# A change to a kernel

A Trainium2 kernel in raw Bass for eight cores. Each change is traced through the code before it is run; then its result is given, and at the end why.

## The inputs

From the reference program:

~~~python
D_MODEL = 1024
BATCH = 8
SEQ = 4096
DEPTH = 1
MIX_WIDTH = D_MODEL
HG_HEADS = 4
HG_DK = 128
HG_DV = 128
HG_KEY_WIDTH = HG_HEADS * HG_DK
HG_VAL_WIDTH = HG_HEADS * HG_DV
HG_CHUNK = 64
ATT_HEADS = 8
ATT_KV_HEADS = 2
ATT_GROUP = ATT_HEADS // ATT_KV_HEADS
ATT_HD = 64
ATT_Q_WIDTH = ATT_HEADS * ATT_HD
ATT_KV_WIDTH = ATT_KV_HEADS * ATT_HD
WINDOW = 128
ATT_BLOCK = 128
HG_COLS = 2 * HG_KEY_WIDTH + 2 * HG_VAL_WIDTH
ATT_COLS = ATT_Q_WIDTH + 2 * ATT_KV_WIDTH
IN_COLS = HG_COLS + ATT_COLS
D_FF = 2816
CONV_W = 3
EPS = 1e-6
def setup_inputs(seed: int = 0) -> dict:
    key = jax.random.key(seed)
    ks = jax.random.split(key, 16)
    f32 = jnp.float32
    nrm = lambda k, shape, s: jax.random.normal(k, shape, f32) * s
    return {
        "x": jax.random.normal(ks[0], (BATCH, SEQ, D_MODEL), f32),
        "norm_mix_w": 1.0 + nrm(ks[1], (DEPTH, D_MODEL), 0.02),
        "w_in": nrm(ks[2], (DEPTH, D_MODEL, IN_COLS), D_MODEL ** -0.5),
        "b_attn": nrm(ks[3], (DEPTH, ATT_COLS), 0.02),
        "lb_logits": nrm(ks[4], (DEPTH + 1, HG_KEY_WIDTH), 0.1),
        "hg_norm_w": 1.0 + nrm(ks[5], (DEPTH, HG_DV), 0.02),
        "sinks": nrm(ks[6], (DEPTH, ATT_HEADS), 0.5),
        "w_out": nrm(ks[7], (DEPTH, MIX_WIDTH, D_MODEL), MIX_WIDTH ** -0.5),
        "norm_ffn_w": 1.0 + nrm(ks[8], (DEPTH, D_MODEL), 0.02),
        "w_gate": nrm(ks[9], (DEPTH, D_MODEL, D_FF), D_MODEL ** -0.5),
        "w_up": nrm(ks[10], (DEPTH, D_MODEL, D_FF), D_MODEL ** -0.5),
        "conv_w": nrm(ks[11], (DEPTH, CONV_W, D_FF), CONV_W ** -0.5),
        "conv_b": nrm(ks[12], (DEPTH, D_FF), 0.02),
        "w_down": nrm(ks[13], (DEPTH, D_FF, D_MODEL), D_FF ** -0.5),
        "final_norm_w": 1.0 + nrm(ks[14], (D_MODEL,), 0.02),
    }
~~~

## The kernel

This version passes the check below. Parts that the changes do not touch are left out, as marked.

~~~python
import os
from contextlib import ExitStack
import numpy as np
import concourse.bass as bass
import concourse.mybir as mybir
from concourse.bass_utils import run_bass_kernel_spmd
F32 = mybir.dt.float32
BF16 = mybir.dt.bfloat16
ALU = mybir.AluOpType
AF = mybir.ActivationFunctionType
P = 128
D = 1024
KC = 8
T = 512
NSUB = 4
SEQ = 4096
DFF = 2816
NFC = 22
INC = 2816
EPS = 1e-6
NW = 11
WSLOT = 2048
C_LBL = 0
C_HGW = 8
C_SINK = 9
C_BQ = 17
C_BK = 21
C_CW = 22
C_CB = 88
C_BV = 110
NCST = 238
def _tiles(specs):
    out, o = [], 0
    for (a, b) in specs:
        out.append((o, a, b))
        o += a * b
    return out
W_IN_FM = [512, 1024, 1536, 0]
W_IN_HI = 2048
W_IN_AKAV = 2560
W_IN_TILES = _tiles([(KC, 256)] * 8 + [(4, 512)] * 2 + [(KC, 256)])
W_OUT_TILES = _tiles([(4, 512)] * 4)
W_GU_TILES = _tiles([(KC, 256)] * 11)
W_DOWN_SPECS = [(nh, fg, 4 if fg < 5 else 2) for nh in range(2) for fg in range(6)]
W_DOWN_TILES = _tiles([(a, 512) for (_, _, a) in W_DOWN_SPECS])
DOWN_TILES = [(4, 0), (4, 4), (4, 8), (4, 12), (4, 16), (2, 20)]
NT = SEQ // T
SC_Q = 128 ** -0.5
N_DOWN = len(W_DOWN_TILES)
N_OUT = len(W_OUT_TILES)
N_GU = 2 * len(W_GU_TILES)
IN_CH = ["g0", "g1", "g2", "g3", "f0", "ak", "f1", "aq0", "f2", "aq1", "f3", "av", "aq2", "aq3",
         "q0", "q1", "q2", "q3", "hi0", "hi1", "hi2", "hi3"]
IN_W = [2, 3, 0, 10, 4, 1, 5, 6, 7, 8, 9]
IN_SEQ = IN_CH[:17] + ["T0"] + IN_CH[17:18] + ["T1"] + IN_CH[18:]
IN_BANKS = [(0, 2, 3, 6, 7)[i % 5] for i in range(14)] + [(0, 3)[i % 2] for i in range(10)]
N_IN = len(IN_CH)
def in_bank(name):
    return IN_BANKS[IN_SEQ.index(name)]
def last_in_bank(bank, end=len(IN_SEQ)):
    had = [IN_SEQ[i] for i in range(end) if IN_BANKS[i] == bank]
    return had[-1] if had else None
def in_tile(name):
    kind, i = name.rstrip("0123"), int(name[-1]) if name[-1].isdigit() else 0
    return {"f": 0, "g": 2, "aq": 4, "q": 6}[kind] + i // 2 if kind in ("f", "g", "aq", "q") else {"hi": 8, "ak": 10, "av": 10}[kind]
def w_base(t):
    return 0 if t == 0 else len(IN_W) + N_OUT + N_GU + (t - 1) * (len(IN_W) + N_DOWN + N_OUT + N_GU)
def w_in_at(t, tile):
    return w_base(t) + IN_W.index(tile)
def w_down_at(t, nh, ti):
    if t + 1 == NT:
        return w_base(NT) + nh * 6 + ti
    return w_base(t + 1) + len(IN_W) + nh * (6 + N_OUT) + ti
def w_out_at(t, i):
    return w_base(t) + len(IN_W) + (6 if t > 0 else 0) + i
def w_gu_at(t, g, up):
    return w_base(t) + len(IN_W) + (N_DOWN if t > 0 else 0) + N_OUT + 2 * g + up
def n_s(t, s):
    return 4 * t + s + 1
def n_in(t, name):
    return N_IN * t + IN_CH.index(name) + 1
def n_c(t, c):
    return NFC * t + c + 1
def n_kv(t, s, ci):
    return 8 * t + 2 * s + ci + 1
def n_u(t, s, kvh):
    return 8 * t + 2 * s + kvh + 1
def n_down(t, nh, pair, ti, si):
    return 48 * t + ((nh * 2 + pair) * 6 + ti) * 2 + si + 1
def n_dend(t, nh, pair, si):
    return n_down(t, nh, pair, 5, si) if (t, nh) != (NT - 1, 1) else n_down(t, nh, pair, 2 + 3 * si, 1)
def n_dadd(t, nh, pair, si):
    return 8 * t + (nh * 2 + pair) * 2 + si + 1
def blocks_of(t, s):
    return [(1, 1)] if t == 0 and s == 0 else [(0, s), (1, 1 + s)]
def input_stage(t):
    def ch(*names):
        for n in names:
            yield ("T", t, int(n[1])) if n[0] == "T" else ("in", t, n)
# ... lines 100 to 112 left out
    yield from ch("q2")
    yield ("sc", t, 1, 0)
    yield ("pv", t, 0, 1)
    yield from ch("T0")
    yield ("aT", t, 0)
    yield from ch("q3")
    yield ("sc", t, 1, 1)
    yield ("pv", t, 1, 0)
    yield from ch("T1", "hi0")
    yield ("sc", t, 2, 0)
    yield ("pv", t, 1, 1)
    yield from ch("hi1")
    yield ("aT", t, 1)
    yield ("sc", t, 2, 1)
    yield ("pv", t, 2, 0)
    yield from ch("hi2")
    yield ("sc", t, 3, 0)
    yield ("pv", t, 2, 1)
    yield from ch("hi3")
    yield ("aT", t, 2)
    yield ("sc", t, 3, 1)
    yield ("pv", t, 3, 0)
def down_groups(t):
    for nh in range(2):
        for pair in range(2):
            if (t, nh) == (NT - 1, 1):
                order = [(ti, si) for si in range(2) for ti in range(6)]
            else:
                order = [(ti, si) for ti in range(6) for si in range(2)]
            for ti, si in order:
                r = [("dn", t, nh, pair, ti, si)]
                if ti == 5:
                    r.append(("da", t, nh, pair, si))
                yield r
def mixer_stage(t):
    groups = down_groups(t - 1) if t > 0 else iter(())
    def dn(n):
        for _ in range(n):
            yield from next(groups, [])
    def at(kind, *which):
        yield (kind, t) + which
# ... lines 154 to 160 left out
    yield from at("kv", 0, 1)
    yield from dn(2)
    yield from at("o", 0)
    yield from dn(1)
    yield from at("one", 0)
    yield from dn(2)
    yield from at("mx", 0)
    yield from at("S", 1)
    yield from at("kv", 1, 0)
    yield from dn(2)
    yield from at("kv", 1, 1)
    yield from dn(1)
    yield from at("op", 0)
    yield from at("o", 1)
    yield from dn(1)
    yield from at("one", 1)
    yield from at("n2q", 0)
    yield from dn(2)
    yield from at("mx", 1)
    yield from at("n2s", 0)
    yield from at("S", 2)
    yield from at("kv", 2, 0)
    yield from dn(2)
    yield from at("n2b", 0)
    yield from at("kv", 2, 1)
    yield from dn(2)
    yield from at("o", 2)
    yield from dn(1)
    yield from at("one", 2)
    yield from dn(2)
    yield from at("mx", 2)
    yield from at("S", 3)
    yield from at("kv", 3, 0)
    yield from dn(2)
    yield from at("op", 1)
    yield from at("kv", 3, 1)
    yield from at("n2q", 1)
    yield from dn(2)
    yield from at("o", 3)
    yield from dn(1)
    yield from at("one", 3)
    yield from at("n2s", 1)
    yield from dn(2)
    yield from at("mx", 3)
    yield from dn(3)
    yield from at("n2b", 1)
    yield from dn(2)
    yield from at("op", 2)
    yield from at("n2q", 2)
    yield from dn(2)
    yield from at("op", 3)
    yield from at("n2s", 2)
    yield from at("n2q", 3)
    yield from dn(2)
    yield from at("n2b", 2)
# ... lines 216 to 220 left out
def ffn_stage(t):
    side = {}
    def put(rnd, *piece):
        side.setdefault(rnd, []).append(piece)
    for s in range(NSUB):
        if t > 0:
            put(2 * s, "fq", t - 1, s)
            put(2 * s + 1, "fs", t - 1, s)
            put(2 * s + 2, "st", t - 1, s)
        if t + 1 < NT:
            put(2 * s + 3, "x", t + 1, s)
            put(3 * s + 8, "n1q", t + 1, s)
            put(3 * s + 9, "n1s", t + 1, s)
            put(3 * s + 11, "n1b", t + 1, s)
# ... lines 235 to 243 left out
def plan():
    for s in range(NSUB + 2):
        if s < NSUB:
            yield ("n1q", 0, s)
        if 1 <= s <= NSUB:
            yield ("n1s", 0, s - 1)
            yield ("n1b", 0, s - 1)
    yield ("masks", 0)
    for t in range(NT):
        yield from input_stage(t)
        yield from mixer_stage(t)
        yield from ffn_stage(t)
    for r in down_groups(NT - 1):
        yield from r
        if r[-1][0] == "da" and r[-1][2] == 1:
            s = 2 * r[-1][3] + r[-1][4]
            yield ("fq", NT - 1, s)
            yield ("fs", NT - 1, s)
            yield ("st", NT - 1, s)
def build_nc():
    nc = bass.Bass("TRN2", target_bir_lowering=False)
    x_d = nc.dram_tensor("x", [SEQ, D], F32, kind="ExternalInput").ap()
    win_d = nc.dram_tensor("w_in", [P, KC * INC], F32, kind="ExternalInput").ap()
    wout_d = nc.dram_tensor("w_out", [P, KC * D], F32, kind="ExternalInput").ap()
    wg_d = nc.dram_tensor("w_gate", [P, KC * DFF], F32, kind="ExternalInput").ap()
    wu_d = nc.dram_tensor("w_up", [P, KC * DFF], F32, kind="ExternalInput").ap()
    wd_d = nc.dram_tensor("w_down", [P, NFC * D], F32, kind="ExternalInput").ap()
    nw_d = nc.dram_tensor("nw3", [P, 3, D], F32, kind="ExternalInput").ap()
    cst_d = nc.dram_tensor("cst", [P, NCST], F32, kind="ExternalInput").ap()
    out_d = nc.dram_tensor("out", [SEQ, D], F32, kind="ExternalOutput").ap()
    scr_cols = KC * INC + KC * D + 2 * KC * DFF + NFC * D
    scr_d = nc.dram_tensor("wscr", [P, scr_cols], BF16, kind="Internal").ap()
    stream = []
    copy_at, copies = {}, 0
    def stream_add(mat, src, tiles, ti):
        nonlocal copies
        o, a, b = tiles[ti]
        first = (mat, ti) not in copy_at
        if first:
            copy_at[mat, ti] = copies
            copies += a * b
        stream.append((src[:, o:o + a * b], a, b, copy_at[mat, ti], first))
# ... lines 286 to 303 left out
    for j, (_, _, _, at, first) in enumerate(stream):
# ... lines 305 to 308 left out
    with ExitStack() as es:
        def sb(name, shape, dt):
            return es.enter_context(nc.sbuf_tensor(name, shape, dt))
        def sem(name):
            return es.enter_context(nc.semaphore(name))
# ... lines 314 to 317 left out
        nw3 = sb("nw3s", [P, 3, D], F32)
# ... lines 319 to 321 left out
        ident = sb("ident", [P, P], BF16)
        ones = sb("ones", [P, P], BF16)
        scanmask = sb("scanmask", [P, T], F32)
        hmask = sb("hmask", [P, 4, P], F32)
        amask = sb("amask", [P, 2, 4, P], BF16)
        shared = sb("shared", [P, 8 * T + 4], F32)
        eb = sb("eb", [P, 4, T], F32)
        qtT = sb("qtT", [P, 4, T], BF16)
        ktT = sb("ktT", [P, 4, T], BF16)
# ... lines 331 to 336 left out
        sTm = [sb(f"sTm{i}", [P, 4, P], BF16) for i in range(2)]
# ... lines 338 to 343 left out
        PT = [sb(f"PT{i}", [P, 2, 512], BF16) for i in range(2)]
        den = sb("den", [P, 8], F32)
        oatt = sb("oatt", [P, 512], BF16)
        mixA = sb("mixA", [P, 4, T], BF16)
        carry = sb("carry", [P, NFC, 2], F32)
        actT = sb("actT", [P, NFC, T], BF16)
        ps_all = es.enter_context(nc.psum_tensor("ps", [P, 8, 512], F32))
        fA = [shared[:, i * T:(i + 1) * T] for i in range(4)]
        fB, fC = ([shared[:, (4 + 2 * n + i) * T:(5 + 2 * n + i) * T] for i in range(2)] for n in range(2))
        vT = shared[:, 0:4 * T].bitcast(BF16).rearrange("p (c t) -> p c t", t=T)
        Gb = [shared[:, 4 * T + i * (T + 2):4 * T + (i + 1) * (T + 2)] for i in range(2)]
        cA = [shared[:, 6 * T + 4 + i * T:6 * T + 4 + (i + 1) * T] for i in range(2)]
        mixH = uT[:, 0:4, :]
        slb = [rs, t1]
        ps = [ps_all[:, i, :] for i in range(8)]
        def psb(i):
            return ps[i].bitcast(BF16).rearrange("p (c t) -> p c t", t=P)
        def heads(ap):
            return ap.rearrange("p (h t) -> p h t", t=P)
        lb, oml = cns[:, 0:4], cns[:, 4:8]
        esink, bq8, tmp4 = cns[:, 12:20], cns[:, 20:24], cns[:, 24:28]
        lnoml, nhalf = cns[:, 28:32], cns[:, 32:33]
        hgw = cst[:, C_HGW:C_HGW + 1]
        bk = cst[:, C_BK:C_BK + 1]
        convw = cst[:, C_CW:C_CW + 66].rearrange("p (c j) -> p c j", j=3)
        convb = cst[:, C_CB:C_CB + NFC]
        bv = cst[:, C_BV:C_BV + 128].rearrange("p (a d) -> p a d", d=64)
        d_cst, d_nw = sem("d_cst"), sem("d_nw")
        d_x = [[sem(f"d_x{b}{s}") for s in range(NSUB)] for b in range(2)]
        d_x0 = [sem(f"d_xf{s}") for s in range(NSUB)]
        d_ol = [sem(f"d_ol{s}") for s in range(NSUB)]
# ... lines 375 to 384 left out
        a_fA, a_fB, a_fC, a_fX, a_eb = sem("a_fA"), sem("a_fB"), sem("a_fC"), sem("a_fX"), sem("a_eb")
        a_gs, a_ktok = sem("a_gs"), sem("a_ktok")
        a_aq, a_vt, a_ak, a_akc = sem("a_aq"), sem("a_vt"), sem("a_ak"), sem("a_akc")
        a_Sbf, a_osq, a_rl, a_rs = sem("a_Sbf"), sem("a_osq"), sem("a_rl"), sem("a_rs")
        a_P, a_mxb, a_G, a_sl = sem("a_P"), sem("a_mxb"), sem("a_G"), sem("a_sl")
        v_c0, v_cst, v_mask = sem("v_c0"), sem("v_cst"), sem("v_mask")
        v_n1, v_n2, v_fin = sem("v_n1"), sem("v_n2"), sem("v_fin")
        v_fC, v_fD, v_fB, v_kt = sem("v_fC"), sem("v_fD"), sem("v_fB"), sem("v_kt")
        v_q, v_va = sem("v_q"), sem("v_va")
        v_sT, v_st, v_S, v_t1, v_mx = sem("v_sT"), sem("v_st"), sem("v_S"), sem("v_t1"), sem("v_mx")
        v_P, v_den, v_rec, v_oa = sem("v_P"), sem("v_den"), sem("v_rec"), sem("v_oa")
        v_down, v_op, v_c1, v_c2, v_act = sem("v_down"), sem("v_op"), sem("v_c1"), sem("v_c2"), sem("v_act")
        g_ms, g_id, g_cst, g_am, g_e1, g_r1 = sem("g_ms"), sem("g_id"), sem("g_cst"), sem("g_am"), sem("g_e1"), sem("g_r1")
        g_e2, g_r2, g_ef, g_rf = sem("g_e2"), sem("g_r2"), sem("g_ef"), sem("g_rf")
        g_h, g_ca, g_va0 = sem("g_h"), sem("g_ca"), sem("g_va0")
        done_with = {}
        for t in range(NT):
            for name in IN_CH:
# ... lines 403 to 412 left out
        def read_out(t, name):
            kind, i = name.rstrip("0123"), int(name[-1]) if name[-1].isdigit() else 3
            if kind == "ak":
                return a_ak, t + 1
            if kind == "T":
                return a_ktok, 2 * t + i + 1
            return {"f": a_fA, "av": v_va, "aq": a_aq, "q": v_q, "g": a_gs, "hi": a_vt}[kind], n_s(t, i)
        def bank_free(t, name):
            i = IN_SEQ.index(name)
            prev = last_in_bank(IN_BANKS[i], i)
            if prev:
                return read_out(t, prev)
            if i == 0 or t == 0:
                return None
            return [None, (a_G, n_c(t - 1, 20)), (v_act, n_c(t - 1, 20)), (a_G, n_c(t - 1, 21)), (v_act, n_c(t - 1, 21))][i]
        def score_bank(kvh):
            return (4, 6)[kvh]
        def pv_bank(kvh):
            return (2, 1)[kvh]
        def gu_banks(c):
            return ((6, 7), (4, 5), (2, 3))[c % 3]
        def casts_until(step):
            kind, t = step[0], step[1]
            if kind == "in":
                return w_in_at(t, in_tile(step[2])) + NW
            if kind == "dn" and t == 0 and step[2] == 0 and step[3] == 1 and step[5] == 0:
                return w_down_at(t, 1, step[4]) + 1
            if kind == "op" and t == 0:
                return w_out_at(t, 0) + NW
            if kind == "gu" and step[2] % 2 == 0:
                return w_gu_at(t, step[2] // 2, 0) + NW
            return 0
        def wtile(j):
            _, a, b, _, _ = stream[j]
            return wsl[j % NW][:, 0:a * b].rearrange("p (a b) -> p a b", b=b)
        def landing(j):
            if stream[j][4]:
                return d_wc[j % NW], 16 * wb_with[j]
            return d_w[j % NW], 16 * (j // NW + 1 - wb_with[j])
        def cols(s):
            return slice(s * P, (s + 1) * P)
        block = es.enter_context(nc.Block())
        @block.tensor
        def _(e):
            landed = set()
            def weights(j):
                if j not in landed:
                    landed.add(j)
                    e.wait_ge(*landing(j))
                return wtile(j)
            def norm_T(src, bank, done):
                pv = psb(bank)
                for c in range(KC):
                    i = e.transpose(out=pv[:, c, :], in_=src[:, c * P:(c + 1) * P], identity=ident[:])
                i.then_inc(done, 1)
            for step in plan():
# ... lines 469 to 636 left out
                elif kind == "gu":
# ... lines 638 to 646 left out
                        if t > 0:
                            e.wait_ge(v_down, n_dadd(t - 1, 1, 1, 1))
                    else:
                        e.wait_ge(a_G, n_c(t, c - 3))
                    for up, bank in ((0, bg), (1, bu)):
                        if c >= 3 and up:
                            e.wait_ge(v_act, n_c(t, c - 3))
# ... lines 654 to 658 left out
        def _(e):
            def square(xin, ub, n, done):
                e.activation(out=ub[:], in_=xin, func=AF.Square, accum_out=stat[:, n:n + 1]).then_inc(done, 1)
# ... lines 662 to 666 left out
            for step in plan():
# ... lines 668 to 684 left out
                elif kind == "in":
                    name = step[2]
                    src = ps[in_bank(name)]
                    ch = name.rstrip("0123")
                    h = int(name[-1]) if name[-1].isdigit() else 0
                    if ch == "f":
                        b = h % 2
                        e.wait_ge(p_in, n_in(t, name))
                        e.activation(out=fA[h], in_=src, func=AF.Exp, scale=-1.0).then_inc(a_fA, 1)
                        if h >= 2:
                            e.wait_ge(v_kt, n_s(t, h - 2))
                        e.wait_ge(a_fA, n_s(t, h))
                        e.activation(out=fB[b], in_=fA[h], func=AF.Ln, bias=1.0).then_inc(a_fB, 1)
                        e.activation(out=fC[b], in_=fA[h], func=AF.Ln, scale=lb[:, h:h + 1], bias=1.0).then_inc(a_fC, 1)
                    elif ch == "g":
                        e.wait_ge(p_in, n_in(t, name))
                        e.activation(out=gsil[:, h, :], in_=src, func=AF.Silu).then_inc(a_gs, 1)
# ... lines 702 to 709 left out
                        e.activation(out=akT[:, P:5 * P], in_=src, func=AF.Identity, bias=bk).then_inc(a_ak, 1)
                elif kind == "fx":
                    h = step[2]
                    b = h % 2
                    e.wait_ge(v_fB, n_s(t, h))
                    e.activation(out=fB[b], in_=fB[b], func=AF.Exp, scale=-1.0, bias=lnoml[:, h:h + 1]).then_inc(a_fX, 1)
                    e.activation(out=eb[:, h, :], in_=eb[:, h, :], func=AF.Exp).then_inc(a_eb, 1)
                elif kind == "T":
                    i = step[2]
# ... lines 719 to 766 left out
                    e.activation(out=vT[:, :, cols(s)], in_=psb(1), func=AF.Copy).then_inc(a_n2, 1)
                elif kind == "cva":
                    c = step[2]
                    e.wait_ge(p_g, n_c(t, c))
                    if c >= 2:
                        e.wait_ge(v_c2, n_c(t, c - 2))
                    e.activation(out=Gb[c % 2][:, 2:T + 2], in_=ps[gu_banks(c)[0]], func=AF.Copy).then_inc(a_G, 1)
                elif kind == "cvb":
                    c = step[2]
                    e.wait_ge(v_c2, n_c(t, c))
                    if c >= 2:
                        e.wait_ge(v_act, n_c(t, c - 2))
                    e.activation(out=slb[c % 2][:], in_=cA[c % 2], func=AF.Silu).then_inc(a_sl, 1)
        @block.vector
        def _(e):
# ... lines 782 to 790 left out
            for step in plan():
# ... lines 792 to 799 left out
                elif kind in ("n1s", "n2s"):
                    s = step[2]
                    if kind == "n1s" and t == 0 and s == 0:
                        e.wait_ge(d_nw, 16)
                    ready, done, nw, n = (g_r1, v_n1, 0, 4 * s + 1) if kind == "n1s" else (g_r2, v_n2, 1, 16 + 4 * s + 1)
                    e.wait_ge(ready, n_s(t, s))
                    e.scalar_tensor_tensor(out=ubf[s % 2][:], in0=xt[xb][:, s, :], scalar=stat[:, n:n + 1], in1=nw3[:, nw, :], op0=ALU.mult, op1=ALU.mult).then_inc(done, 1)
                elif kind == "in":
                    name = step[2]
                    src = ps[in_bank(name)]
                    ch = name.rstrip("0123")
                    h = int(name[-1]) if name[-1].isdigit() else 0
                    if ch == "f":
                        b = h % 2
                        e.wait_ge(a_fC, n_s(t, h))
                        e.tensor_tensor(out=fC[b], in0=fC[b], in1=fB[b], op=ALU.subtract).then_inc(v_fC, 1)
                        e.wait_ge(v_fC, n_s(t, h))
                        e.tensor_tensor_scan(out=eb[:, h, :], data0=scanmask[:], data1=fC[b], initial=0.0, op0=ALU.mult, op1=ALU.add).then_inc(v_fD, 1)
                        e.wait_ge(v_fD, n_s(t, h))
                        e.tensor_tensor(out=fB[b], in0=fB[b], in1=eb[:, h, :], op=ALU.add).then_inc(v_fB, 1)
                    elif ch == "q":
                        e.wait_ge(p_in, n_in(t, name))
                        e.wait_ge(a_eb, n_s(t, h))
# ... lines 823 to 828 left out
                            e.tensor_tensor(out=vaug[:, 1 + s, :, 0:64], in0=src[:, cols(s)].rearrange("p (a d) -> p a d", d=64), in1=bv, op=ALU.add).then_inc(v_va, 1)
                elif kind == "fx":
                    h = step[2]
                    b = h % 2
                    e.wait_ge(a_fX, n_s(t, h))
                    e.tensor_tensor(out=ktT[:, h, :], in0=fA[h], in1=fB[b], op=ALU.mult).then_inc(v_kt, 1)
                elif kind == "sc":
                    s, kvh = step[2:]
                    e.wait_ge(a_P, n_u(t, s, kvh))
# ... lines 838 to 853 left out
                elif kind == "S":
                    s = step[2]
                    e.wait_ge(p_S, n_s(t, s))
                    e.tensor_tensor(out=sTm[s % 2][:], in0=heads(ps[6]), in1=hmask[:], op=ALU.mult).then_inc(v_sT, 1)
                elif kind == "kv":
                    s, ci = step[2:]
                    last = s * P + ci * 64 + 63
# ... lines 861 to 890 left out
                    e.scalar_tensor_tensor(out=xin, in0=xin, scalar=stat[:, 32 + 4 * s + 1:32 + 4 * s + 2], in1=nw3[:, 2, :], op0=ALU.mult, op1=ALU.mult).then_inc(v_fin, 1)
                elif kind == "cvb":
                    c = step[2]
                    G, ca = Gb[c % 2], cA[c % 2]
                    e.wait_ge(g_ca, n_c(t, c))
                    e.scalar_tensor_tensor(out=ca, in0=G[:, 1:T + 1], scalar=convw[:, c, 1:2], in1=ca, op0=ALU.mult, op1=ALU.add).then_inc(v_c1, 1)
                    e.wait_ge(v_c1, n_c(t, c))
                    e.scalar_tensor_tensor(out=ca, in0=G[:, 0:T], scalar=convw[:, c, 0:1], in1=ca, op0=ALU.mult, op1=ALU.add).then_inc(v_c2, 1)
                elif kind == "cvd":
                    c = step[2]
                    e.wait_ge(p_u, n_c(t, c))
# ... lines 902 to 904 left out
        def _(e):
            asked = 0
            def cast(until):
                nonlocal asked
                for j in range(asked, min(until, len(stream))):
                    src, a, b, at, first = stream[j]
                    slot = j % NW
                    if first:
                        if j >= NW:
                            e.wait_ge(*done_with[j - NW])
                            if stream[j - NW][4]:
                                e.wait_ge(d_wb[slot], 16 * wb_with[j - NW])
                        e.dma_start(out=wsl[slot][:, 0:a * b], in_=src).then_inc(d_wc[slot], 16)
                asked = max(asked, min(until, len(stream)))
            def rstd(n, have, e1, r1, count):
                e.wait_ge(have, count)
                e.tensor_scalar(out=stat[:, n + 1:n + 2], in0=stat[:, n:n + 1], scalar1=1.0 / D, scalar2=EPS, op0=ALU.mult, op1=ALU.add).then_inc(e1, 1)
                e.wait_ge(e1, count)
                e.tensor_tensor(out=stat[:, n + 1:n + 2], in0=stat[:, n + 1:n + 2], in1=nhalf, op=ALU.pow).then_inc(r1, 1)
            def x_load(t, s):
                r0 = t * T + s * P
                if t >= 2:
                    e.wait_ge(d_o[t % 2][s], 16 * (t // 2))
                e.dma_start(out=xt[t % 2][:, s, :], in_=x_d[r0:r0 + P, :]).then_inc(d_x[t % 2][s], 16)
            cast(3)
            e.memset(nhalf, -0.5)
            e.memset(ident[:], 1.0).then_inc(g_ms, 1)
            e.wait_ge(g_ms, 1)
            e.affine_select(out=ident[:], in_=ident[:], pattern=[[-1, P]], compare_op=ALU.is_equal, fill=0.0, base=0, channel_multiplier=1).then_inc(g_id, 1)
            cast(NW)
            for step in plan():
                kind, t = step[0], step[1]
                cast(casts_until(step))
                if kind == "masks":
                    e.memset(scanmask[:], 1.0)
                    e.memset(stmp[:], 1.0).then_inc(g_ms, 1)
                    e.memset(hmask[:], 1.0).then_inc(g_ms, 1)
                    e.wait_ge(g_ms, 2)
                    e.affine_select(out=stmp[:], in_=stmp[:], pattern=[[0, 4], [-1, P]], compare_op=ALU.is_ge, fill=0.0, base=-1, channel_multiplier=1).then_inc(g_am, 1)
                    e.wait_ge(g_ms, 3)
                    e.affine_select(out=hmask[:], in_=hmask[:], pattern=[[0, 4], [1, P]], compare_op=ALU.is_ge, fill=0.0, base=0, channel_multiplier=-1).then_inc(g_ms, 1)
                    e.memset(scanmask[:].rearrange("p (c t) -> p c t", t=64)[:, :, 0:1], 0.0)
                    e.memset(ones[:], 1.0)
                    e.wait_ge(v_mask, 1)
                    e.memset(stmp[:], 1.0).then_inc(g_ms, 1)
                    e.wait_ge(g_ms, 5)
                    e.affine_select(out=stmp[:], in_=stmp[:], pattern=[[0, 4], [1, P]], compare_op=ALU.is_ge, fill=0.0, base=0, channel_multiplier=-1).then_inc(g_am, 1)
                    e.memset(hmask[0:64, :, 64:128], 0.0)
                    e.memset(Sst[:], 0.0)
                    e.memset(Sbf[0][:], 0.0)
                    e.memset(carry[:], 0.0)
                    e.memset(akT[:, 0:P], 0.0)
                    e.memset(vaug[:], 1.0).then_inc(g_cst, 1)
                elif kind == "n1q":
# ... lines 959 to 963 left out
                elif kind == "keep":
                    e.wait_ge(p_pv, 8 * t + 8)
                    e.tensor_copy(out=vaug[:, 0], in_=vaug[:, 4]).then_inc(g_va0, 1)
                elif kind == "cva":
                    c = step[2]
                    G, ca = Gb[c % 2], cA[c % 2]
                    if c >= 2:
                        e.wait_ge(v_c2, n_c(t, c - 2))
                    e.tensor_copy(out=G[:, 0:2], in_=carry[:, c, :]).then_inc(g_h, 1)
                    e.wait_ge(a_G, n_c(t, c))
                    e.wait_ge(g_h, n_c(t, c))
                    e.tensor_copy(out=carry[:, c, :], in_=G[:, T:T + 2])
                    if c >= 2:
                        e.wait_ge(a_sl, n_c(t, c - 2))
                    e.tensor_scalar(out=ca, in0=G[:, 2:T + 2], scalar1=convw[:, c, 2:3], scalar2=convb[:, c:c + 1], op0=ALU.mult, op1=ALU.add).then_inc(g_ca, 1)
                elif kind == "st" and t < NT - 1:
                    s = step[2]
                    r0 = t * T + s * P
# ... lines 982 to 986 left out
        def _(e):
            e.dma_start(out=xt[0][:, 0, :], in_=x_d[0:P, :]).then_inc(d_x0[0], 16)
            e.dma_start(out=cst[:], in_=cst_d).then_inc(d_cst, 16)
            e.dma_start(out=nw3[:], in_=nw_d).then_inc(d_nw, 16)
            for s in range(1, NSUB):
                e.dma_start(out=xt[0][:, s, :], in_=x_d[s * P:(s + 1) * P, :]).then_inc(d_x0[s], 16)
            for j, (_, a, b, at, first) in enumerate(stream):
                slot = j % NW
                tile, copy = wsl[slot][:, 0:a * b], scr_d[:, at:at + a * b]
                if first:
                    e.wait_ge(*landing(j))
                    e.dma_start(out=copy, in_=tile).then_inc(d_wb[slot], 16)
                else:
                    e.wait_ge(*done_with[j - NW])
                    if stream[j - NW][4]:
                        e.wait_ge(d_wb[slot], 16 * wb_with[j - NW])
                    by = copied_by[at]
                    e.wait_ge(d_wb[by % NW], 16 * wb_with[by])
                    e.dma_start(out=tile, in_=copy).then_inc(d_w[slot], 16)
            for s in range(NSUB):
                r0 = (NT - 1) * T + s * P
                e.wait_ge(v_fin, n_s(NT - 1, s))
                e.dma_start(out=out_d[r0:r0 + P, :], in_=xt[(NT - 1) % 2][:, s, :]).then_inc(d_ol[s], 16)
            for s in range(NSUB):
                e.wait_ge(d_o[0][s], 16 * (NT // 2))
                e.wait_ge(d_o[1][s], 16 * (NT // 2 - 1))
                e.wait_ge(d_ol[s], 16)
# ... lines 1014 to 1030 left out
    shared = {
        "w_in": np.concatenate([w_in_r[:, :, c0 + hh * 256:c0 + (hh + 1) * 256].reshape(P, -1) for c0 in W_IN_FM for hh in range(2)]
                               + [w_in_r[:, kh * 4:(kh + 1) * 4, W_IN_HI:W_IN_HI + 512].reshape(P, -1) for kh in range(2)]
                               + [w_in_r[:, :, W_IN_AKAV:W_IN_AKAV + 256].reshape(P, -1)], 1),
        "w_out": np.concatenate([w_out_r[:, kh * 4:(kh + 1) * 4, nh * 512:(nh + 1) * 512].reshape(P, -1) for nh in range(2) for kh in range(2)], 1),
        "w_gate": np.concatenate([w_gate_r[:, :, g * 256:(g + 1) * 256].reshape(P, -1) for g in range(11)], 1),
# ... lines 1037 to 1039 left out
    shared = {k: np.ascontiguousarray(v) for k, v in shared.items()}
    nw3 = np.stack([np.asarray(norm_mix_w, f)[0], np.asarray(norm_ffn_w, f)[0], np.asarray(final_norm_w, f)], 0)
# ... lines 1042 to 1058 left out
def kernel(x, norm_mix_w, w_in, b_attn, lb_logits, hg_norm_w, sinks, w_out,
           norm_ffn_w, w_gate, w_up, conv_w, conv_b, w_down, final_norm_w):
    x = np.asarray(x, np.float32)
    B = x.shape[0]
    shared = prep_inputs(x, norm_mix_w, w_in, b_attn, lb_logits, hg_norm_w, sinks, w_out,
                         norm_ffn_w, w_gate, w_up, conv_w, conv_b, w_down, final_norm_w)
# ... lines 1065 to 1073 left out
~~~

## The check

Each version is built for the chip and then run in the instruction-level simulator with its race detector on. The run must end, and the outputs must be finite and agree with the reference within bounds. A version can fail by a data race, a semaphore race, a deadlock, NaN or inf, wrong values, a read of memory that it has not written, or a refusal by the build. The simulator fills memory that was never written with NaN and refuses most reads of bytes that still belong to an earlier tile.

## Change 1, to the kernel above

~~~diff
--- before.py
+++ after.py
@@ -113,24 +113,23 @@
     yield from ch("q2")
     yield ("sc", t, 1, 0)
     yield ("pv", t, 0, 1)
-    yield from ch("T0")
+    yield from ch("T0", "q3")
+    yield ("sc", t, 1, 1)
     yield ("aT", t, 0)
-    yield from ch("q3")
-    yield ("sc", t, 1, 1)
     yield ("pv", t, 1, 0)
     yield from ch("T1", "hi0")
     yield ("sc", t, 2, 0)
     yield ("pv", t, 1, 1)
     yield from ch("hi1")
+    yield ("sc", t, 2, 1)
     yield ("aT", t, 1)
-    yield ("sc", t, 2, 1)
     yield ("pv", t, 2, 0)
     yield from ch("hi2")
     yield ("sc", t, 3, 0)
     yield ("pv", t, 2, 1)
     yield from ch("hi3")
+    yield ("sc", t, 3, 1)
     yield ("aT", t, 2)
-    yield ("sc", t, 3, 1)
     yield ("pv", t, 3, 0)
 def down_groups(t):
     for nh in range(2):
@@ -161,55 +160,54 @@
     yield from at("kv", 0, 1)
     yield from dn(2)
     yield from at("o", 0)
-    yield from dn(1)
+    yield from dn(2)
     yield from at("one", 0)
     yield from dn(2)
-    yield from at("mx", 0)
     yield from at("S", 1)
     yield from at("kv", 1, 0)
+    yield from at("mx", 0)
     yield from dn(2)
     yield from at("kv", 1, 1)
+    yield from at("o", 1)
     yield from dn(1)
     yield from at("op", 0)
-    yield from at("o", 1)
-    yield from dn(1)
     yield from at("one", 1)
     yield from at("n2q", 0)
     yield from dn(2)
-    yield from at("mx", 1)
-    yield from at("n2s", 0)
     yield from at("S", 2)
     yield from at("kv", 2, 0)
+    yield from at("mx", 1)
+    yield from dn(2)
+    yield from at("n2s", 0)
+    yield from at("kv", 2, 1)
+    yield from dn(2)
+    yield from at("o", 2)
     yield from dn(2)
     yield from at("n2b", 0)
-    yield from at("kv", 2, 1)
-    yield from dn(2)
-    yield from at("o", 2)
-    yield from dn(1)
     yield from at("one", 2)
     yield from dn(2)
-    yield from at("mx", 2)
     yield from at("S", 3)
     yield from at("kv", 3, 0)
-    yield from dn(2)
+    yield from at("mx", 2)
+    yield from dn(1)
     yield from at("op", 1)
     yield from at("kv", 3, 1)
     yield from at("n2q", 1)
-    yield from dn(2)
     yield from at("o", 3)
+    yield from dn(2)
+    yield from at("one", 3)
     yield from dn(1)
-    yield from at("one", 3)
     yield from at("n2s", 1)
     yield from dn(2)
     yield from at("mx", 3)
-    yield from dn(3)
+    yield from dn(2)
     yield from at("n2b", 1)
     yield from dn(2)
     yield from at("op", 2)
     yield from at("n2q", 2)
-    yield from dn(2)
+    yield from dn(3)
+    yield from at("n2s", 2)
     yield from at("op", 3)
-    yield from at("n2s", 2)
     yield from at("n2q", 3)
     yield from dn(2)
     yield from at("n2b", 2)
@@ -228,7 +226,7 @@
             put(2 * s + 1, "fs", t - 1, s)
             put(2 * s + 2, "st", t - 1, s)
         if t + 1 < NT:
-            put(2 * s + 3, "x", t + 1, s)
+            put(2 * s + 5, "x", t + 1, s)
             put(3 * s + 8, "n1q", t + 1, s)
             put(3 * s + 9, "n1s", t + 1, s)
             put(3 * s + 11, "n1b", t + 1, s)
@@ -322,9 +320,9 @@
         ident = sb("ident", [P, P], BF16)
         ones = sb("ones", [P, P], BF16)
         scanmask = sb("scanmask", [P, T], F32)
-        hmask = sb("hmask", [P, 4, P], F32)
+        hmask = sb("hmask", [P, P], F32)
         amask = sb("amask", [P, 2, 4, P], BF16)
-        shared = sb("shared", [P, 8 * T + 4], F32)
+        shared = sb("shared", [P, 8 * T], F32)
         eb = sb("eb", [P, 4, T], F32)
         qtT = sb("qtT", [P, 4, T], BF16)
         ktT = sb("ktT", [P, 4, T], BF16)
@@ -346,13 +344,12 @@
         oatt = sb("oatt", [P, 512], BF16)
         mixA = sb("mixA", [P, 4, T], BF16)
         carry = sb("carry", [P, NFC, 2], F32)
+        bnd = sb("bnd", [P, 3, NFC], F32)
         actT = sb("actT", [P, NFC, T], BF16)
         ps_all = es.enter_context(nc.psum_tensor("ps", [P, 8, 512], F32))
-        fA = [shared[:, i * T:(i + 1) * T] for i in range(4)]
-        fB, fC = ([shared[:, (4 + 2 * n + i) * T:(5 + 2 * n + i) * T] for i in range(2)] for n in range(2))
+        fA, fB = ([shared[:, (4 * n + i) * T:(4 * n + i + 1) * T] for i in range(4)] for n in range(2))
         vT = shared[:, 0:4 * T].bitcast(BF16).rearrange("p (c t) -> p c t", t=T)
-        Gb = [shared[:, 4 * T + i * (T + 2):4 * T + (i + 1) * (T + 2)] for i in range(2)]
-        cA = [shared[:, 6 * T + 4 + i * T:6 * T + 4 + (i + 1) * T] for i in range(2)]
+        cA = [shared[:, (4 + i) * T:(5 + i) * T] for i in range(2)]
         mixH = uT[:, 0:4, :]
         slb = [rs, t1]
         ps = [ps_all[:, i, :] for i in range(8)]
@@ -368,7 +365,7 @@
         convw = cst[:, C_CW:C_CW + 66].rearrange("p (c j) -> p c j", j=3)
         convb = cst[:, C_CB:C_CB + NFC]
         bv = cst[:, C_BV:C_BV + 128].rearrange("p (a d) -> p a d", d=64)
-        d_cst, d_nw = sem("d_cst"), sem("d_nw")
+        d_cst, d_nw, d_nw2 = sem("d_cst"), sem("d_nw"), sem("d_nw2")
         d_x = [[sem(f"d_x{b}{s}") for s in range(NSUB)] for b in range(2)]
         d_x0 = [sem(f"d_xf{s}") for s in range(NSUB)]
         d_ol = [sem(f"d_ol{s}") for s in range(NSUB)]
@@ -386,17 +383,17 @@
         a_gs, a_ktok = sem("a_gs"), sem("a_ktok")
         a_aq, a_vt, a_ak, a_akc = sem("a_aq"), sem("a_vt"), sem("a_ak"), sem("a_akc")
         a_Sbf, a_osq, a_rl, a_rs = sem("a_Sbf"), sem("a_osq"), sem("a_rl"), sem("a_rs")
-        a_P, a_mxb, a_G, a_sl = sem("a_P"), sem("a_mxb"), sem("a_G"), sem("a_sl")
+        a_P, a_mxb, a_ca, a_cy, a_sl = sem("a_P"), sem("a_mxb"), sem("a_ca"), sem("a_cy"), sem("a_sl")
         v_c0, v_cst, v_mask = sem("v_c0"), sem("v_cst"), sem("v_mask")
         v_n1, v_n2, v_fin = sem("v_n1"), sem("v_n2"), sem("v_fin")
         v_fC, v_fD, v_fB, v_kt = sem("v_fC"), sem("v_fD"), sem("v_fB"), sem("v_kt")
         v_q, v_va = sem("v_q"), sem("v_va")
         v_sT, v_st, v_S, v_t1, v_mx = sem("v_sT"), sem("v_st"), sem("v_S"), sem("v_t1"), sem("v_mx")
         v_P, v_den, v_rec, v_oa = sem("v_P"), sem("v_den"), sem("v_rec"), sem("v_oa")
-        v_down, v_op, v_c1, v_c2, v_act = sem("v_down"), sem("v_op"), sem("v_c1"), sem("v_c2"), sem("v_act")
+        v_down, v_op, v_c1, v_c2, v_bd, v_act = sem("v_down"), sem("v_op"), sem("v_c1"), sem("v_c2"), sem("v_bd"), sem("v_act")
         g_ms, g_id, g_cst, g_am, g_e1, g_r1 = sem("g_ms"), sem("g_id"), sem("g_cst"), sem("g_am"), sem("g_e1"), sem("g_r1")
         g_e2, g_r2, g_ef, g_rf = sem("g_e2"), sem("g_r2"), sem("g_ef"), sem("g_rf")
-        g_h, g_ca, g_va0 = sem("g_h"), sem("g_ca"), sem("g_va0")
+        g_va0, g_b1, g_b2 = sem("g_va0"), sem("g_b1"), sem("g_b2")
         done_with = {}
         for t in range(NT):
             for name in IN_CH:
@@ -424,7 +421,7 @@
                 return read_out(t, prev)
             if i == 0 or t == 0:
                 return None
-            return [None, (a_G, n_c(t - 1, 20)), (v_act, n_c(t - 1, 20)), (a_G, n_c(t - 1, 21)), (v_act, n_c(t - 1, 21))][i]
+            return [None, (a_sl, n_c(t - 1, 20)), (v_act, n_c(t - 1, 20)), (a_sl, n_c(t - 1, 21)), (v_act, n_c(t - 1, 21))][i]
         def score_bank(kvh):
             return (4, 6)[kvh]
         def pv_bank(kvh):
@@ -433,6 +430,8 @@
             return ((6, 7), (4, 5), (2, 3))[c % 3]
         def casts_until(step):
             kind, t = step[0], step[1]
+            if kind == "n1q" and t == 0:
+                return (2, 3, 5, 7)[step[2]]
             if kind == "in":
                 return w_in_at(t, in_tile(step[2])) + NW
             if kind == "dn" and t == 0 and step[2] == 0 and step[3] == 1 and step[5] == 0:
@@ -647,7 +646,8 @@
                         if t > 0:
                             e.wait_ge(v_down, n_dadd(t - 1, 1, 1, 1))
                     else:
-                        e.wait_ge(a_G, n_c(t, c - 3))
+                        e.wait_ge(v_c2, n_c(t, c - 3))
+                        e.wait_ge(a_cy, n_c(t, c - 3))
                     for up, bank in ((0, bg), (1, bu)):
                         if c >= 3 and up:
                             e.wait_ge(v_act, n_c(t, c - 3))
@@ -688,14 +688,11 @@
                     ch = name.rstrip("0123")
                     h = int(name[-1]) if name[-1].isdigit() else 0
                     if ch == "f":
-                        b = h % 2
                         e.wait_ge(p_in, n_in(t, name))
                         e.activation(out=fA[h], in_=src, func=AF.Exp, scale=-1.0).then_inc(a_fA, 1)
-                        if h >= 2:
-                            e.wait_ge(v_kt, n_s(t, h - 2))
                         e.wait_ge(a_fA, n_s(t, h))
-                        e.activation(out=fB[b], in_=fA[h], func=AF.Ln, bias=1.0).then_inc(a_fB, 1)
-                        e.activation(out=fC[b], in_=fA[h], func=AF.Ln, scale=lb[:, h:h + 1], bias=1.0).then_inc(a_fC, 1)
+                        e.activation(out=fB[h], in_=fA[h], func=AF.Ln, bias=1.0).then_inc(a_fB, 1)
+                        e.activation(out=eb[:, h, :], in_=fA[h], func=AF.Ln, scale=lb[:, h:h + 1], bias=1.0).then_inc(a_fC, 1)
                     elif ch == "g":
                         e.wait_ge(p_in, n_in(t, name))
                         e.activation(out=gsil[:, h, :], in_=src, func=AF.Silu).then_inc(a_gs, 1)
@@ -710,9 +707,8 @@
                         e.activation(out=akT[:, P:5 * P], in_=src, func=AF.Identity, bias=bk).then_inc(a_ak, 1)
                 elif kind == "fx":
                     h = step[2]
-                    b = h % 2
                     e.wait_ge(v_fB, n_s(t, h))
-                    e.activation(out=fB[b], in_=fB[b], func=AF.Exp, scale=-1.0, bias=lnoml[:, h:h + 1]).then_inc(a_fX, 1)
+                    e.activation(out=fB[h], in_=fB[h], func=AF.Exp, scale=-1.0, bias=lnoml[:, h:h + 1]).then_inc(a_fX, 1)
                     e.activation(out=eb[:, h, :], in_=eb[:, h, :], func=AF.Exp).then_inc(a_eb, 1)
                 elif kind == "T":
                     i = step[2]
@@ -767,13 +763,17 @@
                     e.activation(out=vT[:, :, cols(s)], in_=psb(1), func=AF.Copy).then_inc(a_n2, 1)
                 elif kind == "cva":
                     c = step[2]
+                    src = ps[gu_banks(c)[0]]
                     e.wait_ge(p_g, n_c(t, c))
                     if c >= 2:
-                        e.wait_ge(v_c2, n_c(t, c - 2))
-                    e.activation(out=Gb[c % 2][:, 2:T + 2], in_=ps[gu_banks(c)[0]], func=AF.Copy).then_inc(a_G, 1)
+                        e.wait_ge(a_sl, n_c(t, c - 2))
+                    e.activation(out=cA[c % 2], in_=src, func=AF.Identity, scale=convw[:, c, 2:3], bias=convb[:, c:c + 1]).then_inc(a_ca, 1)
+                    if c == 0 and t > 0:
+                        e.wait_ge(g_b2, t)
+                    e.activation(out=carry[:, c, :], in_=src[:, T - 2:T], func=AF.Copy).then_inc(a_cy, 1)
                 elif kind == "cvb":
                     c = step[2]
-                    e.wait_ge(v_c2, n_c(t, c))
+                    e.wait_ge(v_bd, n_c(t, c))
                     if c >= 2:
                         e.wait_ge(v_act, n_c(t, c - 2))
                     e.activation(out=slb[c % 2][:], in_=cA[c % 2], func=AF.Silu).then_inc(a_sl, 1)
@@ -801,6 +801,8 @@
                     s = step[2]
                     if kind == "n1s" and t == 0 and s == 0:
                         e.wait_ge(d_nw, 16)
+                    if kind == "n2s" and t == 0 and s == 0:
+                        e.wait_ge(d_nw2, 16)
                     ready, done, nw, n = (g_r1, v_n1, 0, 4 * s + 1) if kind == "n1s" else (g_r2, v_n2, 1, 16 + 4 * s + 1)
                     e.wait_ge(ready, n_s(t, s))
                     e.scalar_tensor_tensor(out=ubf[s % 2][:], in0=xt[xb][:, s, :], scalar=stat[:, n:n + 1], in1=nw3[:, nw, :], op0=ALU.mult, op1=ALU.mult).then_inc(done, 1)
@@ -810,13 +812,12 @@
                     ch = name.rstrip("0123")
                     h = int(name[-1]) if name[-1].isdigit() else 0
                     if ch == "f":
-                        b = h % 2
                         e.wait_ge(a_fC, n_s(t, h))
-                        e.tensor_tensor(out=fC[b], in0=fC[b], in1=fB[b], op=ALU.subtract).then_inc(v_fC, 1)
+                        e.tensor_tensor(out=eb[:, h, :], in0=eb[:, h, :], in1=fB[h], op=ALU.subtract).then_inc(v_fC, 1)
                         e.wait_ge(v_fC, n_s(t, h))
-                        e.tensor_tensor_scan(out=eb[:, h, :], data0=scanmask[:], data1=fC[b], initial=0.0, op0=ALU.mult, op1=ALU.add).then_inc(v_fD, 1)
+                        e.tensor_tensor_scan(out=eb[:, h, :], data0=scanmask[:], data1=eb[:, h, :], initial=0.0, op0=ALU.mult, op1=ALU.add).then_inc(v_fD, 1)
                         e.wait_ge(v_fD, n_s(t, h))
-                        e.tensor_tensor(out=fB[b], in0=fB[b], in1=eb[:, h, :], op=ALU.add).then_inc(v_fB, 1)
+                        e.tensor_tensor(out=fB[h], in0=fB[h], in1=eb[:, h, :], op=ALU.add).then_inc(v_fB, 1)
                     elif ch == "q":
                         e.wait_ge(p_in, n_in(t, name))
                         e.wait_ge(a_eb, n_s(t, h))
@@ -829,9 +830,8 @@
                             e.tensor_tensor(out=vaug[:, 1 + s, :, 0:64], in0=src[:, cols(s)].rearrange("p (a d) -> p a d", d=64), in1=bv, op=ALU.add).then_inc(v_va, 1)
                 elif kind == "fx":
                     h = step[2]
-                    b = h % 2
                     e.wait_ge(a_fX, n_s(t, h))
-                    e.tensor_tensor(out=ktT[:, h, :], in0=fA[h], in1=fB[b], op=ALU.mult).then_inc(v_kt, 1)
+                    e.tensor_tensor(out=ktT[:, h, :], in0=fA[h], in1=fB[h], op=ALU.mult).then_inc(v_kt, 1)
                 elif kind == "sc":
                     s, kvh = step[2:]
                     e.wait_ge(a_P, n_u(t, s, kvh))
@@ -854,7 +854,7 @@
                 elif kind == "S":
                     s = step[2]
                     e.wait_ge(p_S, n_s(t, s))
-                    e.tensor_tensor(out=sTm[s % 2][:], in0=heads(ps[6]), in1=hmask[:], op=ALU.mult).then_inc(v_sT, 1)
+                    e.tensor_tensor(out=sTm[s % 2][:], in0=heads(ps[6]), in1=hmask[:].unsqueeze(1).to_broadcast([P, 4, P]), op=ALU.mult).then_inc(v_sT, 1)
                 elif kind == "kv":
                     s, ci = step[2:]
                     last = s * P + ci * 64 + 63
@@ -891,11 +891,14 @@
                     e.scalar_tensor_tensor(out=xin, in0=xin, scalar=stat[:, 32 + 4 * s + 1:32 + 4 * s + 2], in1=nw3[:, 2, :], op0=ALU.mult, op1=ALU.mult).then_inc(v_fin, 1)
                 elif kind == "cvb":
                     c = step[2]
-                    G, ca = Gb[c % 2], cA[c % 2]
-                    e.wait_ge(g_ca, n_c(t, c))
-                    e.scalar_tensor_tensor(out=ca, in0=G[:, 1:T + 1], scalar=convw[:, c, 1:2], in1=ca, op0=ALU.mult, op1=ALU.add).then_inc(v_c1, 1)
+                    src, ca = ps[gu_banks(c)[0]], cA[c % 2]
+                    e.wait_ge(a_ca, n_c(t, c))
+                    e.scalar_tensor_tensor(out=ca[:, 1:T], in0=src[:, 0:T - 1], scalar=convw[:, c, 1:2], in1=ca[:, 1:T], op0=ALU.mult, op1=ALU.add).then_inc(v_c1, 1)
                     e.wait_ge(v_c1, n_c(t, c))
-                    e.scalar_tensor_tensor(out=ca, in0=G[:, 0:T], scalar=convw[:, c, 0:1], in1=ca, op0=ALU.mult, op1=ALU.add).then_inc(v_c2, 1)
+                    e.scalar_tensor_tensor(out=ca[:, 2:T], in0=src[:, 0:T - 2], scalar=convw[:, c, 0:1], in1=ca[:, 2:T], op0=ALU.mult, op1=ALU.add).then_inc(v_c2, 1)
+                    if c == 0 and t > 0:
+                        e.wait_ge(g_b2, t)
+                    e.tensor_tensor(out=ca[:, 0:2], in0=ca[:, 0:2], in1=bnd[:, 1:3, c], op=ALU.add).then_inc(v_bd, 1)
                 elif kind == "cvd":
                     c = step[2]
                     e.wait_ge(p_u, n_c(t, c))
@@ -926,33 +929,33 @@
                 if t >= 2:
                     e.wait_ge(d_o[t % 2][s], 16 * (t // 2))
                 e.dma_start(out=xt[t % 2][:, s, :], in_=x_d[r0:r0 + P, :]).then_inc(d_x[t % 2][s], 16)
-            cast(3)
+            cast(1)
             e.memset(nhalf, -0.5)
             e.memset(ident[:], 1.0).then_inc(g_ms, 1)
             e.wait_ge(g_ms, 1)
             e.affine_select(out=ident[:], in_=ident[:], pattern=[[-1, P]], compare_op=ALU.is_equal, fill=0.0, base=0, channel_multiplier=1).then_inc(g_id, 1)
-            cast(NW)
             for step in plan():
                 kind, t = step[0], step[1]
                 cast(casts_until(step))
                 if kind == "masks":
+                    cast(NW)
                     e.memset(scanmask[:], 1.0)
                     e.memset(stmp[:], 1.0).then_inc(g_ms, 1)
                     e.memset(hmask[:], 1.0).then_inc(g_ms, 1)
                     e.wait_ge(g_ms, 2)
                     e.affine_select(out=stmp[:], in_=stmp[:], pattern=[[0, 4], [-1, P]], compare_op=ALU.is_ge, fill=0.0, base=-1, channel_multiplier=1).then_inc(g_am, 1)
                     e.wait_ge(g_ms, 3)
-                    e.affine_select(out=hmask[:], in_=hmask[:], pattern=[[0, 4], [1, P]], compare_op=ALU.is_ge, fill=0.0, base=0, channel_multiplier=-1).then_inc(g_ms, 1)
+                    e.affine_select(out=hmask[:], in_=hmask[:], pattern=[[1, P]], compare_op=ALU.is_ge, fill=0.0, base=0, channel_multiplier=-1).then_inc(g_ms, 1)
                     e.memset(scanmask[:].rearrange("p (c t) -> p c t", t=64)[:, :, 0:1], 0.0)
                     e.memset(ones[:], 1.0)
                     e.wait_ge(v_mask, 1)
                     e.memset(stmp[:], 1.0).then_inc(g_ms, 1)
                     e.wait_ge(g_ms, 5)
                     e.affine_select(out=stmp[:], in_=stmp[:], pattern=[[0, 4], [1, P]], compare_op=ALU.is_ge, fill=0.0, base=0, channel_multiplier=-1).then_inc(g_am, 1)
-                    e.memset(hmask[0:64, :, 64:128], 0.0)
+                    e.memset(hmask[0:64, 64:128], 0.0)
                     e.memset(Sst[:], 0.0)
                     e.memset(Sbf[0][:], 0.0)
-                    e.memset(carry[:], 0.0)
+                    e.memset(bnd[:], 0.0)
                     e.memset(akT[:, 0:P], 0.0)
                     e.memset(vaug[:], 1.0).then_inc(g_cst, 1)
                 elif kind == "n1q":
@@ -964,18 +967,14 @@
                 elif kind == "keep":
                     e.wait_ge(p_pv, 8 * t + 8)
                     e.tensor_copy(out=vaug[:, 0], in_=vaug[:, 4]).then_inc(g_va0, 1)
-                elif kind == "cva":
-                    c = step[2]
-                    G, ca = Gb[c % 2], cA[c % 2]
-                    if c >= 2:
-                        e.wait_ge(v_c2, n_c(t, c - 2))
-                    e.tensor_copy(out=G[:, 0:2], in_=carry[:, c, :]).then_inc(g_h, 1)
-                    e.wait_ge(a_G, n_c(t, c))
-                    e.wait_ge(g_h, n_c(t, c))
-                    e.tensor_copy(out=carry[:, c, :], in_=G[:, T:T + 2])
-                    if c >= 2:
-                        e.wait_ge(a_sl, n_c(t, c - 2))
-                    e.tensor_scalar(out=ca, in0=G[:, 2:T + 2], scalar1=convw[:, c, 2:3], scalar2=convb[:, c:c + 1], op0=ALU.mult, op1=ALU.add).then_inc(g_ca, 1)
+                    if t > 0:
+                        e.wait_ge(v_bd, n_c(t - 1, NFC - 1))
+                        e.wait_ge(a_cy, n_c(t - 1, NFC - 1))
+                        e.tensor_tensor(out=bnd[:, 0, :], in0=carry[:, :, 0], in1=convw[:, :, 0], op=ALU.mult).then_inc(g_b1, 1)
+                        e.tensor_tensor(out=bnd[:, 1, :], in0=carry[:, :, 1], in1=convw[:, :, 1], op=ALU.mult).then_inc(g_b1, 1)
+                        e.tensor_tensor(out=bnd[:, 2, :], in0=carry[:, :, 1], in1=convw[:, :, 0], op=ALU.mult)
+                        e.wait_ge(g_b1, 2 * t)
+                        e.tensor_tensor(out=bnd[:, 1, :], in0=bnd[:, 1, :], in1=bnd[:, 0, :], op=ALU.add).then_inc(g_b2, 1)
                 elif kind == "st" and t < NT - 1:
                     s = step[2]
                     r0 = t * T + s * P
@@ -987,11 +986,13 @@
         def _(e):
             e.dma_start(out=xt[0][:, 0, :], in_=x_d[0:P, :]).then_inc(d_x0[0], 16)
             e.dma_start(out=cst[:], in_=cst_d).then_inc(d_cst, 16)
-            e.dma_start(out=nw3[:], in_=nw_d).then_inc(d_nw, 16)
+            e.dma_start(out=nw3[:, 0, :], in_=nw_d[:, 0, :]).then_inc(d_nw, 16)
             for s in range(1, NSUB):
                 e.dma_start(out=xt[0][:, s, :], in_=x_d[s * P:(s + 1) * P, :]).then_inc(d_x0[s], 16)
             for j, (_, a, b, at, first) in enumerate(stream):
                 slot = j % NW
+                if j == 4:
+                    e.dma_start(out=nw3[:, 1:3, :], in_=nw_d[:, 1:3, :]).then_inc(d_nw2, 16)
                 tile, copy = wsl[slot][:, 0:a * b], scr_d[:, at:at + a * b]
                 if first:
                     e.wait_ge(*landing(j))
~~~

### Trace

1. The diff, in order.
 - input_stage: `("sc", t, 1, 1)`, `("sc", t, 2, 1)` and `("sc", t, 3, 1)` move ahead of `aT` 0, 1 and 2.
 - mixer_stage: `mx`, `o`, `n2s`, `n2b` and `dn` counts are reordered.
 - ffn_stage: the `x` load moves from round 2s+3 to 2s+5.
 - Buffers: `hmask` becomes [P, P], `shared` shrinks to 8*T, `bnd` [P, 3, 22] is new, `fB` gets four slots, `fC` and `Gb` go, `cA` moves to columns 4T..6T.
 - Semaphores: `d_nw2`, `a_ca`, `a_cy`, `v_bd`, `g_b1`, `g_b2` come in; `a_G`, `g_h`, `g_ca` go. `bank_free` and the `gu` wait change with them.
 - Casts are started later, by `n1q` step, with `cast(NW)` at `masks`.
 - The forget-gate chain works in `eb` in place of `fC`.
 - The convolution reads the gate bank from PSUM on ScalarE and VectorE; Pool only prepares `bnd` at `keep`.
 - `nw3` is loaded by two DMAs.

2. Reordered plan. Do the down groups still add up? The printed `dn` counts before sum to 34, and after to 34, so the omitted tail receives the same remainder. PE, ACT, DVE and Pool iterate the same `plan()`. `sc` (1,1) still follows `pv` (0,1) and precedes its own `pv`; `aT` 0 still precedes `pv` (1,0). `o` 1 follows `mx` 0, `o` 2 follows `mx` 1, and `o` 3 follows `mx` 2. `n2q` 1 still follows `op` 1, and `n2s` 2 still follows `n2q` 2. Waits within `o`, `one`, `op`, `aT` and `n2b` lie in omitted lines and cannot be checked further.

3. The `x` load. For s = 0 it is round 5 against `n1q` at round 8; for s = 3 it is 11 against 17. The preceding store is at 2s+2, and `e.wait_ge(d_o[t % 2][s], ...)` stays inside `x_load`. Order is kept.

4. `hmask`. Increments of `g_ms`: ident 1, stmp 2, hmask 3, the select 4, stmp again 5. The waits 2, 3 and 5 are unchanged. The mask is the same for four heads, and `.unsqueeze(1).to_broadcast([P, 4, P])` gives a zero step in a free dimension, with dim 0 still stepping one row. The product is [P, 4, P] on both inputs, one of them from PSUM. Values agree.

5. Casts and the sync queue. Can the sync queue stall before the second `nw3` load? It first waits for `landing(0)` to `landing(3)`. Pool issues tile 0 by `cast(1)`, then reaches 2, 3, 5 and 7 at the four `n1q` steps. Tile 3 is issued at s = 2. The `x` loads those steps need were queued on sync before the stream loop, so nothing circles back. `cast(NW)` fills slots 0..10, all with j < NW and no wait. The first input step asks for tile 0 + 11 = 11, as before. VectorE waits `d_nw2` at 16 before the first `n2s`; row 2 is used later on the same engine. Closed.

6. Forget gate. For h = 0: ACT writes fA[0], waits a_fA, writes fB[0] and eb[:,0]. DVE waits a_fC; fB was written by the ACT instruction before it, and ScalarE is strict FIFO by the Trainium skill's tensor engine page. Subtract, scan and add are separated by v_fC and v_fD. The scan is in place with equal addresses, so each element is read before it is written. h = 2 and 3 no longer reuse slots, so the dropped `v_kt` wait protected a reuse that no longer exists.

7. Does ACT's early write into `eb` for tile t+1 overtake DVE's readers in tile t? Formerly DVE's own scan wrote it. ACT's `cvb` for c = 21 waits `v_bd` at n_c(t, 21), and DVE reaches that only after its `q` and `kv` steps of tile t. The `f` steps of t+1 come after on ACT. Ordered.

8. `shared` overlap. fB occupies 4T..8T, cA 4T..6T, vT 0..4T. ACT writes cA over fB[0] and fB[1]; DVE's last reads are the `ktT` products. In tile t > 0, `e.wait_ge(g_b2, t)` comes after the first cA write, so it does not help. The cover is the mixer: ACT's `n2b` copy follows PE transposes of `ubf`, which DVE writes at `n2s`, after `fx` in DVE order. In the other direction ACT reads cA by Silu, PE waits `a_sl` of c = 21 in `bank_free` before it goes on to f0, and ACT waits `p_in` of f0 before it writes fB. Both closed.

9. Convolution arithmetic. ca = w2*G + b; ca[1:T] adds w1*G[0:T-1]; ca[2:T] adds w0*G[0:T-2]. The edge needs w1*c1 + w0*c0 at column 0 and w0*c1 at column 1. `bnd[:,1]` is c1*w1 + c0*w0 and `bnd[:,2]` is c1*w0; `bnd[:, 1:3, c]` has two elements. Tile 0 adds the memset zeros. Values match. Each DVE instruction has at most one PSUM input, and Pool touches only SBUF.

10. `bnd` and `carry` order. Keep at t = 1: g_b1 reaches 2 and is waited at 2*1; g_b2 reaches 1. At t = 7 these are 14 and 7. The third product has no increment but precedes the g_b2 instruction on Pool, and each Q7 core works its own partitions in sequence. Pool's writes to `bnd` wait `v_bd` at 22t; its carry reads wait `a_cy` at 22t. ACT rewrites carry only after g_b2 = t, at c = 0, which covers c = 1..21. All 22 carry columns are written in tile 0 before keep 1. Whether keep is yielded for tile 7 is in an omitted line.
 Who orders the tile 0 `bnd` zeros with DVE? They precede the `g_cst` increment on `vaug`, which DVE fills in the input stage; the wait itself is not printed.

11. Circular waits in `cva`. ACT at c waits its own `a_sl` at c-2, so `cvb` c-2 must precede `cva` c in the plan. PE needs `v_act` at c-3 before the up half of c. The order of those rounds is in omitted lines 235 to 243; nothing printed shows the reverse order.

12. PSUM reuse. PE writes gate bank c after `v_c2` and `a_cy` of c-3, covering both readers. For the next tile, bank 2 (gate of c = 20) waits `a_sl` of 20 and bank 6 (c = 21) waits `a_sl` of 21. Silu waits `v_bd`, hence the DVE reads, and follows the ACT reads on its queue. Bank 4 (c = 19) is older on both engines. Write-against-read is ordered.

13. Two readers of one gate bank. DVE starts its first read at `e.wait_ge(a_ca, n_c(t, c))`, while ACT's carry read of `src[:, T - 2:T]` is still to run; nothing printed makes DVE wait `a_cy`. The Trainium skill's PSUM page says ScalarE read against VectorE read on one bank and quadrant raises a collision on silicon. For the simulator, both accesses are reads of unchanging data, so values do not depend on order. Whether its detector counts read against read is not printed. The risk stays open.

14. Slots `slb`. Silu at c waits `v_act` at c-2, unchanged. The `v_c1` wait orders column 1 before the edge addition, and the edge addition does not touch 2:T. `v_bd` is the last of three DVE instructions, so Silu sees all three.

15. Weighing. No certain fault was met. The riskiest new access is DVE's gate-bank read beside ACT's carry copy; its write hazards are closed by `e.wait_ge(v_c2, n_c(t, c - 3))` and `e.wait_ge(a_cy, n_c(t, c - 3))`, and only the read-read overlap stays open. The forecast is that the version passes, with a bank conflict as the main alternative.

Verdict before the run: it passes the check (chance of passing: 66 in 100).

### Result

The version failed with a data race.

~~~text
PsumBankConflict: PSUM bank conflict (core 0): DVE READ(ps) and the earlier Activation READ(ps) both use PSUM bank 6, partitions 0-31, and nothing orders them: the earlier instruction is Activation instruction #89 and engine DVE is only synchronized with Activation instructions through #88.
Prior Instruction I-10732 : ACT Activation out=[dt.float32@carry_set:[[44, 128], [1, 2]]] in=[dt.float32@ps_set+3582:[[4096, 128], [1, 2]], 0, 1, 0] func=ActivationFunctionType.Copy  update:S[a_cy]++1
Current Instruction I-13429 : DVE TensorScalarPtr out=[dt.float32@shared_set+2049:[[4096, 128], [1, 511]]] in=[dt.float32@ps_set+3072:[[4096, 128], [1, 511]], dt.float32@csts_set+23:[[238, 128], [1, 1]], dt.float32@shared_set+2049:[[4096, 128], [1, 511]]] op0=AluOpType.mult reverse0=False op1=AluOpType.add reverse1=False apply_transpose=False is_tensor_scalar_addr=False is_scalar_tensor_tensor=True is_tensor_tensor_scan=False negate_second_output=False  update:S[v_c1]++1
~~~

## Trying a fix

Step 13 found it: Activation #89, the `a_cy` copy at offset 3582 (6*512 + 510), against DVE's `v_c1` read at 3072, chunk 0; DVE's `a_ca` wait reaches only #88. A repair can order DVE after the copy; waiting `a_cy` before the first tap also covers the second.

~~~diff
--- before.py
+++ after.py
@@ -894,4 +894,5 @@
                     src, ca = ps[gu_banks(c)[0]], cA[c % 2]
                     e.wait_ge(a_ca, n_c(t, c))
+                    e.wait_ge(a_cy, n_c(t, c))
                     e.scalar_tensor_tensor(out=ca[:, 1:T], in0=src[:, 0:T - 1], scalar=convw[:, c, 1:2], in1=ca[:, 1:T], op0=ALU.mult, op1=ALU.add).then_inc(v_c1, 1)
                     e.wait_ge(v_c1, n_c(t, c))
~~~

ScalarE makes one `a_cy` increment per chunk, so `n_c(t, c)` is exact, and both DVE taps now follow both ScalarE reads. The copy never waits for DVE's work on its own chunk; at chunk 0 it needs `g_b2`, which DVE needs too. The main risk is a second fault hidden so far: a left-out line may not yield `keep` for the last tile, or the reordered pieces may meet in a bank in later tiles. Chance of passing: 73 in 100.

The patched version passed the check.

The run confirms that ordering both taps behind the carry copy clears the conflict; the patched version was not run on a chip. The patch cures the fault. It gives up the overlap of that copy with the first tap. At chunk 0 of a tile with `t > 0` the taps now also wait for `g_b2`, because the copy does. "at chunk 0 it needs `g_b2`" holds only for `t > 0`. The `a_ca` wait is now redundant, and no other printed place needs mending.

## Why change 1 failed

The deciding rule is the Trainium skill's PSUM page: two engines on one bank and quadrant collide, reads against reads included. A chip would be harmed if the two overlap: the page measured ScalarE-read with VectorE-read raising the error and returning wrong data. This kernel on a chip: not run. Before the change VectorE's taps read `Gb` in SBUF, so the gate bank had one reader.

The trace in hindsight. Step 13 reached the exact pair and then let it go. It wrote that "both accesses are reads of unchanging data, so values do not depend on order" and that whether the detector counts read against read "is not printed". The first was an assumption that two reads of unchanging data are harmless in any order; the second is true of the printed text. But the PSUM page, cited in that step, says colliding reads mostly get wrong data, so the pair had to be ordered whatever the detector counts.

Step 15 said that no certain fault was met and forecast a pass, calling the pair an open risk although no printed wait orders it; that weighing was false. Step 12 considered only writes against reads when it passed PSUM reuse.

Step 5 misworded a bound: the first input step casts until 11, which is tiles 0 to 10. The `dn` sums of 34 recount correctly. The trace named no second fault, and the patched version showed none in the check.

To carry over. When a change makes a second engine read or write a PSUM bank directly, list every access of the first engine to the same bank and quadrants. Check that a wait orders each of them before or after the new access, reads included.
